# A change to a kernel

A Trainium2 kernel in raw Bass. Each change is traced through the code before it is run; then its result is given, and at the end why.

## The inputs

From the reference program:

~~~python
D_MODEL = 1024
BATCH = 1
SEQ = 512
DEPTH = 2
HEAD_DIM = 64
BLOCK = 128
EPS = 1e-6
FOX_HEADS = 4
MLA_HEADS = 4
MLA_Q_RANK = 256
MLA_KV_RANK = 128
MLA_NOPE_DIM = 64
MLA_ROPE_DIM = 32
MLA_V_DIM = 64
ROPE_THETA = 10000.0
SWA_HEADS = 4
SWA_KV_HEADS = 2
WINDOW = 128
DSA_HEADS = 4
DSA_IDX_HEADS = 8
DSA_IDX_DIM = 32
DSA_TOPK_MAX = 256
N_ALIBI = SWA_HEADS + DSA_HEADS
N_EXPERTS = 16
N_GROUPS = 4
EXPERTS_PER_GROUP = N_EXPERTS // N_GROUPS
TOP_K_EXPERTS = 2
D_EXPERT = 256
IN_SIZES = (
    FOX_HEADS * HEAD_DIM, FOX_HEADS * HEAD_DIM, FOX_HEADS * HEAD_DIM, FOX_HEADS,
    MLA_Q_RANK, MLA_KV_RANK, MLA_ROPE_DIM,
    SWA_HEADS * HEAD_DIM, SWA_KV_HEADS * HEAD_DIM, SWA_KV_HEADS * HEAD_DIM,
    DSA_HEADS * HEAD_DIM, HEAD_DIM, HEAD_DIM,
    DSA_IDX_HEADS * DSA_IDX_DIM, DSA_IDX_DIM, DSA_IDX_HEADS,
)
N_IN = sum(IN_SIZES)
D_MIX = FOX_HEADS * HEAD_DIM + MLA_HEADS * MLA_V_DIM + SWA_HEADS * HEAD_DIM + DSA_HEADS * HEAD_DIM
def setup_inputs(seed: int = 0) -> dict:
    key = jax.random.key(seed)
    ks = jax.random.split(key, 24)
    f32 = jnp.float32
    nrm = lambda k, shape, s: jax.random.normal(k, shape, f32) * s
    D = D_MODEL
    return {
        'x': nrm(ks[0], (BATCH, SEQ, D), 1.0),
        'c': nrm(ks[1], (BATCH, D), 1.0),
        'w_ada': nrm(ks[2], (DEPTH, D, 6 * D), 0.5 * D ** -0.5),
        'b_ada': nrm(ks[3], (DEPTH, 6 * D), 0.02),
        'g_norm1': 1.0 + nrm(ks[4], (DEPTH, D), 0.02),
        'w_in': nrm(ks[5], (DEPTH, D, N_IN), D ** -0.5),
        'b_forget': 1.0 + nrm(ks[6], (DEPTH, FOX_HEADS), 0.1),
        'g_q_mla': 1.0 + nrm(ks[7], (DEPTH, MLA_Q_RANK), 0.02),
        'w_q_up': nrm(ks[8], (DEPTH, MLA_Q_RANK, MLA_HEADS * (MLA_NOPE_DIM + MLA_ROPE_DIM)), MLA_Q_RANK ** -0.5),
        'g_kv_mla': 1.0 + nrm(ks[9], (DEPTH, MLA_KV_RANK), 0.02),
        'w_kv_up': nrm(ks[10], (DEPTH, MLA_KV_RANK, MLA_HEADS * (MLA_NOPE_DIM + MLA_V_DIM)), MLA_KV_RANK ** -0.5),
        'sinks': nrm(ks[11], (DEPTH, SWA_HEADS), 0.5),
        'w_out': nrm(ks[12], (DEPTH, D_MIX, D), D_MIX ** -0.5),
        'g_norm2': 1.0 + nrm(ks[13], (DEPTH, D), 0.02),
        'w_router': nrm(ks[14], (D, N_EXPERTS), D ** -0.5),
        'b_router': nrm(ks[15], (N_EXPERTS,), 0.01),
        'w_gate': nrm(ks[16], (DEPTH, N_EXPERTS, D, D_EXPERT), D ** -0.5),
        'w_up': nrm(ks[17], (DEPTH, N_EXPERTS, D, D_EXPERT), D ** -0.5),
        'w_down': nrm(ks[18], (DEPTH, N_EXPERTS, D_EXPERT, D), D_EXPERT ** -0.5),
        'g_final': 1.0 + nrm(ks[19], (D,), 0.02),
    }
def setup_inputs(seed=0):
    import zlib
    import numpy as np
    out = dict(_drawn_inputs(seed))
    spreads = {}
    factors = {'g_norm1': 2.819,
     'b_forget': 3.225,
     'g_q_mla': 8.0,
     'g_kv_mla': 4.598,
     'g_final': 8.053,
     'sinks': 8.0}
    for name, (base, spread) in spreads.items():
        noise = np.random.default_rng([zlib.crc32(name.encode()), seed]).standard_normal(out[name].shape)
        drawn = base * np.exp(spread * noise) if base else spread * noise
        out[name] = __import__('jax').numpy.asarray(drawn.astype(out[name].dtype))
    for name, factor in factors.items():
        out[name] = (out[name] * factor).astype(out[name].dtype)
    return out
~~~

## The kernel

This version passes the check below. Parts that the changes do not touch are left out, as marked.

~~~python
import concourse.bass as bass
from concourse import mybir
import math
import numpy as np
F32 = mybir.dt.float32
I32 = mybir.dt.int32
ALU = mybir.AluOpType
ACT = mybir.ActivationFunctionType
AX = mybir.AxisListType
P = 128
SEQ, D, DEPTH = 512, 1024, 2
TT = SEQ // P
KT = D // P
HD = 64
# ... lines 15 to 18 left out
NOPE, ROPE = 64, 32
# ... lines 20 to 32 left out
ROUNDS = 3
# ... lines 34 to 36 left out
FORCED, FIRST = 4, 2
SLOTS_OF = 5
STEPS = [("L", 0, (3, 4)), ("L", 1, (0, 1)), ("H", 4, (2,)), ("H", 5, (3,)), ("H", 6, (4,)), ("L", 2, (0, 1)), ("H", 7, (2,)),
         ("H", 8, (3,)), ("L", 3, (4, 0)), ("H", 9, (1,)), ("H", 10, (2,))]
LOOP_TILE, LOOP_SLOT = 11, 3
STATIC = len(STEPS)
TILES = STATIC + 1
LOOP_AT = STATIC - 1
LAST = STATIC - 1
LAST_TILE = STEPS[LAST][1]
# ... lines 47 to 56 stand in the diff
    return list(zip([tile + 4] if kind == "H" else [2 * tile, 2 * tile + 1], slots))
USERS = {q: [(r, e) for r in range(STATIC) for e, at in experts_of(r) if at == q] for q in range(SLOTS_OF)}
USERS[LOOP_SLOT] = USERS[LOOP_SLOT] + [(STATIC, NE - 1)]
def landings(t):
    return 16 * ((t + 1) // 2)
def nth_use(r, q):
    return [n for n, _ in USERS[q]].index(r) + 1
GROUPS = "ABCD"
UNITS = [(g, i, h) for g in GROUPS for i in range(TT) for h in range(HEADS)]
QUADS = [(g, i) for g in GROUPS for i in range(TT)]
# ... lines 67 to 77 left out
def plan(l):
# ... lines 79 to 112 left out
    if l < DEPTH - 1:
# ... lines 114 to 141 left out
def trunk(nc, x_in, c_in, w_ada, b_ada, g_norm1, w_in, b_forget, g_q_mla, w_q_up, g_kv_mla, w_kv_up, sinks,
# ... lines 143 to 148 left out
    tok = sb("tok", TT, D)
# ... lines 150 to 175 left out
    bada = sb("bada", P)
# ... lines 177 to 186 left out
    rstd = small[:, 20:24]
# ... lines 188 to 203 left out
    iota, before, token1 = route[:, 0:P], route[:, P:2 * P], route[:, 2 * P:2 * P + 2 * TT]
# ... lines 205 to 220 left out
    latent = tok[:, :, :].rearrange("p i n -> p (i n)")
# ... lines 222 to 231 left out
    late = tok[:, :, :].rearrange("p i n -> p (i n)")
# ... lines 233 to 246 left out
    last_sel, gate_diag = tflat[:, 0:SEQ], tflat[:, SEQ:SEQ + len(ON_PE) * P]
    norm_diag = pflat[:, 0:SEQ]
    junk = tflat[:, D:D + 512]
    kept_gate, last_ids, last_slot = tiny[:, 96:104], tiny[:, 104:108], tiny[:, 108:110]
    freed = shared[:, 2 * D + 6144:2 * D + 2 * 6144].rearrange("p (a n) -> p a n", n=D)
    choice = [[tok[:, 0, :], tok[:, 1, :]]] + [[freed[:, 2 * i, :], freed[:, 2 * i + 1, :]] for i in range(TT - 1)]
    final_gain = wbuf[:, 0:D]
    first_sel = pflat[:, 0:SEQ].rearrange("p (i n) -> p i n", i=TT)
    forced_at = selmask[:, 704:704 + TT * FIRST].rearrange("p (i e) -> p i e", e=FIRST)
    xg, ysb = [tok[:, s, :] for s in range(2)], [tok[:, 2 + s, :] for s in range(2)]
    xgT = [hT[:, 2 * s:2 * s + 2, :].rearrange("p a n -> p (a n)") for s in range(2)]
    key, unsorted, order, place, base, wide, excess, jump = [selmask[:, 512 + 16 * n:528 + 16 * n] for n in range(8)]
    beyond = selmask[:, 640:704].rearrange("p (e n) -> p e n", n=4)
    hidt = pflat[:, D:D + 256]
    sg = [tflat[:, D + 256 * s:D + 256 * (s + 1)] for s in range(2)]
    hid = [tflat[:, D + 512 + 256 * s:D + 512 + 256 * (s + 1)] for s in range(2)]
    mod_rows = nc.dram_tensor("mod_rows", [3, D], F32, kind="Internal").ap()
    norm_rows2 = nc.dram_tensor("norm_rows2", [SEQ, D], F32, kind="Internal").ap()
    y_rows = nc.dram_tensor("y_rows", [MAX_TILES * P, D], F32, kind="Internal").ap()
    banks = [nc.alloc_psum_tensor(f"bank{n}", [P, 512], F32) for n in range(8)]
    sem = nc.alloc_semaphore
    consts_landed, consts_set = sem("consts_landed"), sem("consts_set")
# ... lines 269 to 275 stand in the diff
    first_squares, first_root = sem("first_squares"), sem("first_root")
    first_rows = sem("first_rows")
    fin_rows = sem("fin_rows")
    norm1_landed, scale1_ready = sem("norm1_landed"), sem("scale1_ready")
    small_landed, nsink_ready = sem("small_landed"), sem("nsink_ready")
    ada_landed, ada_used = [sem(f"ada_landed{n}") for n in range(ADA_SLOTS)], sem("ada_used")
    row_ready, sum_used = sem("row_ready"), sem("sum_used")
    win_landed = [sem(f"win_landed{n}") for n in range(len(CHUNKS))]
    rope_landed, wout_landed = sem("rope_landed"), sem("wout_landed")
    psum_filled, act_drained, dve_drained = sem("psum_filled"), sem("act_drained"), sem("dve_drained")
    dve_step, act_step = sem("dve_step"), sem("act_step")
    parts_filled, root_ready, xhat_ready = sem("parts_filled"), sem("root_ready"), sem("xhat_ready")
# ... lines 288 to 301 left out
    choice_landed = [sem(f"choice_landed{n}") for n in range(TT)]
    combined = sem("combined")
    both = range(2)
    gu_landed = [[sem(f"gu_landed{l}{n}") for n in range(SLOTS_OF)] for l in range(DEPTH)]
    d_landed = [[sem(f"d_landed{l}{n}") for n in range(SLOTS_OF)] for l in range(DEPTH)]
    hidt_filled, hidt_ready = [[sem(f"{n}{l}") for l in range(DEPTH)] for n in ("hidt_filled", "hidt_ready")]
    idx_ready, y_cleared = [sem(f"idx_ready{l}") for l in range(DEPTH)], sem("y_cleared")
    xg_landed = [[sem(f"xg_landed{l}{n}") for n in both] for l in range(DEPTH)]
    xt_filled, xt_act, xt_dve = [[sem(f"{n}{l}") for l in range(DEPTH)] for n in ("xt_filled", "xt_act", "xt_dve")]
    gu_filled, silu_ready, hidden_ready = [[sem(f"{n}{l}") for l in range(DEPTH)] for n in ("gu_filled", "silu_ready", "hidden_ready")]
    down_filled, y_taken = [[sem(f"{n}{l}") for l in range(DEPTH)] for n in ("down_filled", "y_taken")]
    y_stored = [[sem(f"y_stored{l}{n}") for n in both] for l in range(DEPTH)]
# ... lines 314 to 320 stand in the diff
    index = {(l, name): n for n, (l, name, _) in enumerate(jobs)}
    drainer = {(l, name): engine for l, name, engine in jobs}
    ordinal, count, count_of = {}, {"act": 0, "dve": 0}, []
    for l, name, engine in jobs:
        count[engine] += 1
        ordinal[l, name] = count[engine]
        count_of = count_of[0:l] + [dict(count)]
    RING = 6
    now = [0]
# ... lines 330 to 363 left out
        return eng.value_load(turns_i[0:1, 0:1], min_val=1, max_val=OTHERS)
    CONSTS, SMALLS = 4, 18 + 2
    totals = {norm1_landed: 16, scale1_ready: 1, scale2_ready: 1, small_landed: SMALLS * 16, ada_used: ROUNDS * KT,
              row_ready: ROUNDS, sum_used: ROUNDS, rows_landed: 5 * 16, ranked: 1,
              rope_landed: 32, wout_landed: 16,
              parts_filled: TT + 1, parts_copied: TT + 1, root_ready: 2 * TT, xhat_ready: TT, relu_used: 3 * IDX_HEADS, topk_done: 3,
              cq_squared: 3, latents_ready: 1, krope_ready: 2 + HEADS, qrope_ready: 1, nsink_ready: 1,
              forget_ready: 1, softplus_ready: 1, shares_ready: len(QUADS),
              probs_ready: len(UNITS), o_filled: len(QUADS), o_drained: len(QUADS),
# ... lines 373 to 379 stand in the diff
        totals[landed] = 16
    for landed in ada_landed:
        totals[landed] = SLOT_OF.count(ada_landed.index(landed)) * 16
    totals[mod2_stored], totals[mod2_landed] = 48, 48
    totals[narrow_landed] = (len(INDEX_PARTS) - 1) * 16
    def need(eng, signal, n):
        eng.wait_ge(signal, now[0] * totals[signal] + n)
    with nc.Block() as block:
        @block.gpsimd
        def _(pool):
# ... lines 390 to 395 left out
            for l in range(DEPTH):
# ... lines 397 to 408 left out
                for h in range(HEADS):
                    nc.gpsimd.tensor_tensor(kBr[32 * h:32 * h + 32, :], krT[0:32, :], krS[0:32, :], ALU.add).then_inc(krope_ready, 1)
# ... lines 411 to 426 left out
                pool.wait_ge(y_cleared, 16 * (OTHERS + 1))
                need(pool, kept_ready, 2)
                pool.wait_ge(y_stored[l][1], 16 * (LOOP_AT // 2))
                pool.wait_ge(y_stored[l][0], turns * 16 + 16 * (LOOP_AT // 2))
                pool.sem_inc(pool_passed, 1)
                pool.wait_ge(xt_act[l], turns + TILES)
                pool.sem_inc(pool_passed, 1)
                for i in range(TT):
                    for c in range(2):
# ... lines 436 to 446 stand in the diff
            step = [0]
            def link(ins):
                step[0] += 1
                ins.then_inc(act_step, 1)
                act.wait_ge(act_step, step[0])
            def norm_root(i, squares, roots, n):
                nc.scalar.activation(tok[:, i, :], x[:, i, :], ACT.Square, accum_out=ss[:, i:i + 1]).then_inc(squares, 1)
                act.wait_ge(squares, n)
                nc.scalar.activation(rstd[:, i:i + 1], ss[:, i:i + 1], ACT.Sqrt, bias=epsc, scale=1.0 / D).then_inc(roots, 1)
            def half_squares(i, m, out, to):
                return nc.scalar.activation(to, x[:, i, m * 512:(m + 1) * 512], ACT.Square, accum_out=out[:, i:i + 1])
            def drain(name, *moves):
                wait_filled(act, name)
                for dst, src in moves:
                    last = nc.scalar.activation(dst, src, ACT.Copy)
                last.then_inc(act_drained, 1)
            def drain_pair(name, dst, m):
# ... lines 464 to 470 stand in the diff
            for l in range(DEPTH):
                now[0] = l
                need(act, scale1_ready, 1)
                for k in range(1, KT, 2):
                    wait_filled(act, ("h1", k))
                    nc.scalar.activation(hT[:, k, :], bank(("h1", k))[:, :], ACT.Identity,
                                         bias=modT[:, k:k + 1], scale=scaleT[:, k:k + 1]).then_inc(act_drained, 1)
                def relus(i, first):
                    for h in range(first, first + 4):
# ... lines 480 to 503 left out
                nc.scalar.activation(nsink, sinkb, ACT.Copy, scale=-1.0).then_inc(nsink_ready, 1)
                link(nc.scalar.activation(nbfg, bfg, ACT.Copy, scale=-1.0))
# ... lines 506 to 509 left out
                for name, dst, r in (("ssq", rq, QR), ("ssk", rk, KVR)):
                    wait_filled(act, name)
                    nc.scalar.activation(dst, bank(name)[:, :], ACT.Sqrt, bias=epsc, scale=1.0 / r).then_inc(act_drained, 1)
# ... lines 513 to 519 left out
                nc.scalar.activation(positive, z, ACT.Relu, bias=nbfg, scale=-1.0).then_inc(act_drained, 1)
                link(nc.scalar.activation(softplus, softplus, ACT.Exp, scale=-1.0))
# ... lines 522 to 535 left out
                def exps(u):
# ... lines 537 to 540 left out
                    nc.scalar.activation(t, t, ACT.Exp, bias=nmax[:, u:u + 1], scale=-1.0,
# ... lines 542 to 545 left out
                def keep_shares(q):
# ... lines 547 to 549 left out
                    nc.scalar.activation(share_of[q % 2], bank(("R", q))[:, 0:2 * P], ACT.Copy).then_inc(act_drained, 1)
# ... lines 551 to 567 left out
                def modulate2(dst, src, k):
                    return nc.scalar.activation(dst, src, ACT.Identity, bias=mod2[:, 1, k:k + 1], scale=mod2[:, 0, k:k + 1])
                def first_half(i, to):
                    link(half_squares(i, 0, half_ss, to))
                    link(nc.scalar.activation(half_bias[:, i:i + 1], half_ss[:, i:i + 1], ACT.Identity, bias=epsc, scale=1.0 / D))
                def second_half(i, to):
                    link(half_squares(i, 1, ss, to))
                    nc.scalar.activation(rstd[:, i:i + 1], ss[:, i:i + 1], ACT.Sqrt, bias=half_bias[:, i:i + 1],
                                         scale=1.0 / D).then_inc(root_ready, 1)
                def x_turned(i):
                    drain(("h2", i, 0), (hT[:, 0:4, i * P:(i + 1) * P], bank(("h2", i, 0))[:, :].rearrange("p (k n) -> p k n", k=4)))
                def copy_parts(name, n, at):
                    need(act, parts_filled, n)
                    nc.scalar.activation(parts[at], bank(name)[:, 0:P], ACT.Copy).then_inc(parts_copied, 1)
                copy_parts("rbias", 1, TT)
                for i in range(TT):
                    need(act, x_added, 2 * i + 1)
                    first_half(i, tok[:, i, 0:512])
# ... lines 586 to 591 left out
                    second_half(i, tok[:, i, 512:D])
# ... lines 593 to 629 left out
                    if r + 2 < TILES:
                        turned(r % 2, 2 * (r + 2) + 1)
                    store_tile(r)
                turns = turns_of(act)
                with act.Fori(0, turns) as j:
                    silu(0, j + (LOOP_AT + 1))
                    turned(0, j * 2 + (2 * TILES + 1))
                    act.wait_ge(y_taken[l], j * 2 + (2 * LOOP_AT + 2))
                    act.sem_inc(act_passed, 1)
                    store(bass.ds(j * P + LOOP_TILE * P, P), 0)
# ... lines 640 to 648 stand in the diff
            def link(ins):
                step[0] += 1
                ins.then_inc(dve_step, 1)
                dve.wait_ge(dve_step, step[0])
            def norm_rows(i, n, after, ready, roots):
                dve.wait_ge(roots, n)
                after(nc.vector.reciprocal(rstd[:, i:i + 1], rstd[:, i:i + 1]))
                nc.vector.tensor_scalar(tok[:, i, :], x[:, i, :], rstd[:, i:i + 1], None, ALU.mult).then_inc(ready, 1)
            def scale1():
                nc.vector.scalar_tensor_tensor(out=scaleT[:, 0:8], in0=modT[:, 8:16], scalar=1.0, in1=vecT[:, 0:8],
                                               op0=ALU.add, op1=ALU.mult).then_inc(scale1_ready, 1)
            def rank(dst, src, tmp):
                full = [P, src.shape[1], 4, 4]
                tmp = tmp.rearrange("p (g j) -> p g j", j=16).rearrange("p g (a b) -> p g a b", b=4)
                mine, other = src.unsqueeze(3).to_broadcast(full), src.unsqueeze(2).to_broadcast(full)
                link(nc.vector.tensor_tensor(tmp, other, mine, ALU.subtract))
# ... lines 665 to 671 stand in the diff
                norm_rows(i, i + 1, link, first_rows, first_root)
            def ada_step(b):
                need(dve, ada_landed[SLOT_OF[b]], 16 * (SLOT_OF[0:b].count(SLOT_OF[b]) + 1))
                total, k = ada_sum[b // KT], b % KT
                if k == 0:
                    nc.vector.tensor_scalar(total, ada_slot(b), cact[:, 0:1], None, ALU.mult).then_inc(ada_used, 1)
                else:
                    need(dve, ada_used, b)
                    nc.vector.scalar_tensor_tensor(out=total, in0=ada_slot(b), scalar=cact[:, k:k + 1], in1=total,
                                                   op0=ALU.mult, op1=ALU.add).then_inc(ada_used, 1)
# ... lines 682 to 684 left out
            def add_bias(at, turned, first):
                return nc.vector.tensor_tensor(modT[:, at:at + 16].rearrange("p (n j) -> p j n", j=4),
                                               turned.rearrange("p (j n r) -> p j n r", j=4, r=32)[:, :, :, 0],
                                               biasT[:, first:first + 16].rearrange("p (n j) -> p j n", j=4), ALU.add)
# ... lines 689 to 701 left out
            for l in range(DEPTH):
                now[0] = l
                need(dve, scale1_ready, 1)
                for k in range(0, KT, 2):
                    wait_filled(dve, ("h1", k))
                    nc.vector.tensor_scalar(hT[:, k, :], bank(("h1", k))[:, :], scaleT[:, k:k + 1], modT[:, k:k + 1],
                                            ALU.mult, ALU.add).then_inc(dve_drained, 1)
# ... lines 709 to 714 left out
                def index_sums(i, first):
                    sc = score[:, 0:P * (i + 1)]
                    for h in range(first, first + 4):
# ... lines 718 to 722 left out
                        else:
                            nc.vector.scalar_tensor_tensor(out=sc, in0=r, scalar=wi[:, i, h:h + 1], in1=sc,
                                                           op0=ALU.mult, op1=ALU.add).then_inc(relu_used, 1)
                        need(dve, relu_used, n + 1)
                def top(i):
                    at, w = P * (i * (i + 1) // 2 - 1), P * (i + 1)
                    sc = score[:, 0:w]
                    link(nc.vector.tensor_tensor(sc[:, i * P:w], sc[:, i * P:w], causal[:, SEQ - P:SEQ], ALU.add))
# ... lines 731 to 738 left out
                dve.wait_ge(consts_landed, CONSTS * 16)
# ... lines 740 to 752 left out
                link(nc.vector.reciprocal(rq, rq))
                link(nc.vector.reciprocal(rk, rk))
# ... lines 755 to 763 left out
                nc.vector.tensor_tensor_scan(decay, softplus, positive, 0.0, ALU.add, ALU.add).then_inc(forget_ready, 1)
# ... lines 765 to 772 left out
                nc.vector.tensor_tensor(qBr, rope1, rope2, ALU.add).then_inc(qrope_ready, 1)
                def scores(u):
# ... lines 775 to 785 left out
                    scale = (NOPE + ROPE) ** -0.5 if g == "B" else HD ** -0.5
                    wait_filled(dve, ("S", u))
                    nc.vector.tensor_tensor_reduce(t[:, 0:n], bank(("S", u))[:, 0:n], mask, -scale,
                                                   nsink[:, h:h + 1] if g == "C" else BIG, ALU.add, ALU.min,
# ... lines 790 to 805 left out
                nc.vector.scalar_tensor_tensor(out=scaleT[:, 8:16], in0=modT[:, 32:40], scalar=1.0, in1=vecT[:, 8:16],
                                               op0=ALU.add, op1=ALU.mult).then_inc(scale2_ready, 1)
# ... lines 808 to 815 left out
                for q, quad in enumerate(QUADS):
# ... lines 817 to 821 left out
                    if q % TT == TT - 1 and l < DEPTH - 1:
                        ada_step(2 * KT + q // TT)
                    need(dve, probs_ready, HEADS * (q + 1))
                    nc.vector.reciprocal(rsd[q % 2], sums[:, q * HEADS:(q + 1) * HEADS]).then_inc(shares_ready, 1)
# ... lines 826 to 838 left out
                def root(i):
                    need(dve, root_ready, i + 1)
                    link(nc.vector.reciprocal(rstd[:, i:i + 1], rstd[:, i:i + 1]))
                def logits(i):
                    wait_filled(dve, ("router", i))
                    nc.vector.scalar_tensor_tensor(out=rout[:, 6, i * NE:(i + 1) * NE], in0=bank(("router", i))[:, P:P + NE],
                                                   scalar=rstd[:, i:i + 1], in1=rbias[:, :], op0=ALU.mult, op1=ALU.add)\
# ... lines 846 to 848 left out
                def rows2(i):
                    nc.vector.tensor_scalar(tok[:, i, :].rearrange("p (k q) -> p q k", k=KT), x[:, i, :].rearrange("p (q k) -> p q k", k=KT),
                                            rstd[:, i:i + 1], None, ALU.mult).then_inc(rows2_ready, 1)
                def modulate2(dst, src, k):
                    return nc.vector.tensor_scalar(dst, src, mod2[:, 0, k:k + 1], mod2[:, 1, k:k + 1], ALU.mult, ALU.add)
                for i in range(TT):
                    for m in range(2):
# ... lines 856 to 864 left out
                        nc.vector.tensor_tensor(xs, xs, tring[:, n % 2, :], ALU.add).then_inc(x_added, 1)
                        if m == 0 and i < TT - 1 and l < DEPTH - 1:
# ... lines 867 to 882 left out
                    if i == 1 and l < DEPTH - 1:
# ... lines 884 to 889 left out
                link(nc.vector.tensor_tensor(r[1].rearrange("p (i e) -> p i e", e=NE), r[0].rearrange("p (i e) -> p i e", e=NE),
                                             brt.unsqueeze(1).to_broadcast([P, TT, NE]), ALU.add))
                rank(quads(r[2]), quads(r[1]), selmask[:, 0:256])
                link(nc.vector.scalar_tensor_tensor(out=r[3], in0=r[2], scalar=2.0, in1=r[1], op0=ALU.is_lt, op1=ALU.mult))
                link(nc.vector.tensor_reduce(r[4][:, 0:16], quads(r[3]), AX.X, ALU.add))
# ... lines 895 to 900 left out
                nc.vector.tensor_tensor(r[7], mk[:, 0, :], mk[:, 1, :], ALU.add).then_inc(chosen, 1)
                def of_choice(dst, src):
                    for c in range(2):
                        link(nc.vector.tensor_tensor(prod[:, c, :], mk[:, c, :], src, ALU.mult))
                    link(nc.vector.tensor_reduce(dst, prod.rearrange("p c (i e) -> p (c i) e", e=NE), AX.X, ALU.add))
                gates, den = tiny[:, 0:8], tiny[:, 8:12]
                of_choice(gates, r[0])
                link(nc.vector.tensor_tensor(den, gates[:, 0:TT], gates[:, TT:2 * TT], ALU.add))
                link(nc.vector.reciprocal(den, den))
                link(nc.vector.tensor_tensor(gates[:, 0:TT], gates[:, 0:TT], den, ALU.mult))
                nc.vector.tensor_tensor(gates[:, TT:2 * TT], gates[:, TT:2 * TT], den, ALU.mult).then_inc(gates_ready, 1)
                if l < DEPTH - 1:
# ... lines 913 to 916 left out
                link(nc.vector.scalar_tensor_tensor(out=forced_at, in0=by_expert(bank("pos")[:, 0:64]), scalar=1.0, in1=by_expert(r[7]),
                                                    op0=ALU.add, op1=ALU.mult))
# ... lines 919 to 924 left out
                if l < DEPTH - 1:
                    mod_drain(2)
                more, upto, first = tiny[:, 16:32], tiny[:, 32:48], tiny[:, 48:64]
                link(nc.vector.scalar_tensor_tensor(out=key, in0=cnt, scalar=-float(NE), in1=number, op0=ALU.mult, op1=ALU.add))
# ... lines 929 to 937 left out
                link(nc.vector.tensor_reduce(place, greater, AX.X, ALU.add))
                nc.vector.scalar_tensor_tensor(out=base, in0=place, scalar=8.0, in1=place, op0=ALU.max, op1=ALU.add)
# ... lines 940 to 944 left out
                link(nc.vector.tensor_reduce(more, beyond, AX.X, ALU.add))
                link(nc.vector.tensor_tensor_scan(upto, ones[:, 0:NE], more, 0.0, ALU.mult, ALU.add))
                link(nc.vector.tensor_tensor(first, upto, more, ALU.subtract))
                link(nc.vector.tensor_scalar(first, first, 2.0, float(2 * TILES + 7), ALU.mult, ALU.add))
                link(nc.vector.tensor_tensor(first, first, base, ALU.subtract))
                link(nc.vector.scalar_tensor_tensor(out=jump, in0=wide, scalar=-1.0 / HALF, in1=first, op0=ALU.mult, op1=ALU.add))
# ... lines 951 to 955 left out
                link(nc.vector.tensor_tensor(four(rowf), four(rowf), over(base), ALU.add))
                link(nc.vector.scalar_tensor_tensor(out=rowf, in0=rowf, scalar=float(HALF), in1=pos, op0=ALU.mult, op1=ALU.add))
                rows = tiny[:, 64:72]
                of_choice(rows, rowf)
                link(nc.vector.tensor_scalar(row_of, rows, -8.0 * HALF, None, ALU.add))
# ... lines 961 to 984 left out
                link(nc.vector.tensor_reduce(tiny[:, 88:88 + OTHERS], ends, AX.X, ALU.add))
# ... lines 986 to 988 left out
                nc.vector.tensor_scalar(turns_i, upto[:, NE - 1:NE], 1.0, None, ALU.add).then_inc(routed, 1)
                link(nc.vector.tensor_scalar(kept_gate, tiny[:, 72:80], float(LAST_TILE), None, ALU.not_equal))
                nc.vector.scalar_tensor_tensor(out=kept_row, in0=rows, scalar=-8.0 * HALF, in1=kept_gate,
                                               op0=ALU.add, op1=ALU.mult).then_inc(kept_ready, 1)
                nc.vector.tensor_tensor(kept_gate, kept_gate, gates, ALU.mult).then_inc(kept_ready, 1)
                wait_filled(dve, "inv")
                nc.vector.tensor_scalar(token_of, inverted[:, 0:MAX_TILES], -1.0, 0.0, ALU.add, ALU.max)\
                    .then_inc(tokens_ready, 1)
                nc.vector.tensor_scalar(last_slot[:, 0:1], inverted[:, LAST_TILE:LAST_TILE + 1], -1.0, None, ALU.add)
# ... lines 998 to 1006 left out
                def spread_plan():
                    wait_drained(dve, "inv")
                    link(nc.vector.tensor_scalar(last_ids, multiples, -1.0, last_slot[:, 0:1], ALU.mult, ALU.add))
# ... lines 1010 to 1012 left out
                    need(dve, kept_ready, 2)
                    for n, (i, c) in enumerate(ON_PE):
                        last = nc.vector.tensor_scalar(gate_diag[:, n * P:(n + 1) * P], ident[:, :],
                                                       kept_gate[:, c * TT + i:c * TT + i + 1], None, ALU.mult)
# ... lines 1017 to 1034 left out
                with dve.Fori(0, turns) as j:
                    hidden(0, j + (LOOP_AT + 1))
                    turned(0, j * 2 + (2 * TILES + 2))
                    dve.wait_ge(y_stored[l][0], j * 16 + 16 * (LOOP_AT // 2))
                    dve.sem_inc(dve_passed, 1)
                    output(0, j * 2 + (2 * LOOP_AT + 1))
                need(dve, last_silu, 1)
                nc.vector.tensor_tensor(hid[1], banks[3][:, 256:512], sg[1], ALU.mult).then_inc(last_hidden, 1)
                dve.wait_ge(y_stored[l][1], 16 * (LOOP_AT // 2))
                for m in range(2):
# ... lines 1045 to 1067 stand in the diff
                    else:
                        dve.wait_ge(consts_landed, (CONSTS + 1) * 16)
                        nc.vector.scalar_tensor_tensor(out=tok[:, i, :], in0=x[:, i, :], scalar=rstd[:, i:i + 1],
# ... lines 1071 to 1085 stand in the diff
                if l < DEPTH - 1:
                    wait_drained(dve, ("mod", 2))
                    dve.wait_ge(norm1_landed, (l + 2) * 16)
                    scale1()
        @block.tensor
        def _(pe):
            def mm(dst, lhsT, rhs, first=True, last=True):
                return nc.tensor.matmul(dst, lhsT, rhs, start=first, stop=last)
            def features(name, rows, w, rhs, kt):
                wait_bank(pe, name)
# ... lines 1096 to 1105 left out
            def turn_rows(name, k):
                turn(name, [(bank(name)[:, i * P:(i + 1) * P], tok[:, i, k * P:(k + 1) * P], P) for i in range(TT)])
# ... lines 1108 to 1113 left out
                last.then_inc(sum_used, 1)
            def turn_mods(r):
                need(pe, row_ready, r + 1)
                turn(("mod", r), [(bank(("mod", r))[:, j * P:(j + 1) * P], ada_row[:, j * P:(j + 1) * P], P) for j in range(4)])
            now[0] = 0
            pe.wait_ge(crep_ready, 1)
            for k in range(KT):
                pe.wait_ge(first_ada_landed[k], 16)
                for n in range(4):
                    last = mm(banks[6][32 * n:32 * n + 32, :], crep[:, k, :], first_slot(k)[:, n * 512:(n + 1) * 512],
# ... lines 1124 to 1131 stand in the diff
                        turn_rows(("h1", m), m)
            pe.wait_ge(first_row_ready, 1)
            pe.wait_ge(first_bias_ready, 1)
            for j in range(4):
                last = nc.tensor.transpose(banks[7][:, j * P:(j + 1) * P], ada_row[:, j * P:(j + 1) * P], ident[:, :])
            last.then_inc(first_rows_turned, 1)
            pe.wait_ge(consts_set, 5)
            for l in range(DEPTH):
                now[0] = l
                if l == 0:
                    for k in range(RING, KT):
                        turn_rows(("h1", k), k)
# ... lines 1144 to 1149 stand in the diff
                            last = norm_turn(k, i)
                            if i == TT - 1:
                                last.then_inc(psum_filled, 1)
                    for k in range(RING, KT):
                        wait_bank(pe, ("h1", k))
                        for i in range(TT):
                            last = norm_turn(k, i)
                        last.then_inc(psum_filled, 1)
                need(pe, win_landed[0], 16)
                wait_bank(pe, ("qi", 0))
# ... lines 1160 to 1186 left out
                turn("bias", [(bank("bias")[:, 0:48], bada[0:48, :], 48)])
# ... lines 1188 to 1362 left out
                if l < DEPTH - 1:
# ... lines 1364 to 1374 left out
                if l < DEPTH - 1:
                    turn_mods(2)
                need(pe, first_sel_ready, 1)
                for half in range(2):
                    for k in range(4):
                        at = (4 * half + k) * P
                        for i in range(TT):
                            last = mm(banks[6 + half][:, k * P:(k + 1) * P], tok[:, i, at:at + P], first_sel[:, i, :], i == 0, i == TT - 1)
# ... lines 1383 to 1491 left out
                for m in range(2):
                    for f in range(2):
                        last = mm(banks[6 + m][:, :], hid[1][:, f * P:(f + 1) * P], d[:, f, m * 512:(m + 1) * 512], f == 0, f == 1)
                    last.then_inc(last_filled, 1)
                need(pe, last_ready, 1)
                plan_of = {key: [n for n, (i, c) in enumerate(ON_PE) if i == key[0]] for key in BACK}
                def from_last(i, m):
                    need(pe, last_y, m + 1 if BACK_BANK[m][i] < 6 else 2)
                    last = mm(banks[BACK_BANK[m][i]][:, :], last_sel[:, i * P:(i + 1) * P], ysb[1][:, m * 512:(m + 1) * 512],
                              True, not plan_of[i, m])
                    if not plan_of[i, m]:
                        last.then_inc(spread_back, 1)
                def from_choices(i, m):
                    need(pe, choice_landed[i], 32)
                    for n in plan_of[i, m]:
                        last = mm(banks[BACK_BANK[m][i]][:, :], gate_diag[:, n * P:(n + 1) * P],
                                  choice[i][ON_PE[n][1]][:, m * 512:(m + 1) * 512], False, n == plan_of[i, m][-1])
                    last.then_inc(spread_back, 1)
                for i, m in BACK[0:4]:
                    from_last(i, m)
# ... lines 1512 to 1520 stand in the diff
                return b_ada[bass.ds(l, 1)].rearrange("a (r n) -> (a r) n", n=P)[first:last, :]
            def layer(l, t):
                return t[bass.ds(l, 1)]
            def flat(l, t, pattern, **kw):
                return layer(l, t).rearrange(pattern, **kw)
            def load_columns(l, n):
                columns, at = flat(l, w_in, "a (k p) n -> p (a k) n", p=P), 0
                for first, cols in INDEX_PARTS if n == 0 else [(CHUNK_AT[n], CHUNKS[n][1])]:
                    sp.dma_start(slot(n, CHUNKS[n][1])[:, :, at:at + cols], columns[:, :, first:first + cols],
# ... lines 1530 to 1534 left out
            def load_small(l):
                wq = flat(l, w_q_up, "a (k p) (h e) -> p (a k) h e", p=P, h=HEADS)
                wkv = flat(l, w_kv_up, "a p (h b e) -> p (a h) b e", h=HEADS, b=2)
                sp.dma_start(bada[0:32, :], flat_bias(l, 2 * D // P, 48)).then_inc(small_landed, 16)
                sp.dma_start(bada[32:48, :], flat_bias(min(l + 1, DEPTH - 1), 0, 16)).then_inc(small_landed, 16)
# ... lines 1540 to 1549 left out
                                 wq[:, k, :, NOPE:]).then_inc(small_landed, 16)
                    for a in range(2):
                        sp.dma_start(wq_s[:, k, :].rearrange("p (h b e) -> p h b e", h=HEADS, b=2)[:, :, a, :],
                                     wq[:, k, :, NOPE + 16 * (1 - a):NOPE + 16 * (2 - a)],
                                     allow_slow_non_contiguous=True).then_inc(small_landed, 16)
                sp.dma_start(wk_n[:, :].rearrange("p (h e) -> p h e", h=HEADS), wkv[:, :, 0, :]).then_inc(small_landed, 16)
                sp.dma_start(wk_v[:, :].rearrange("p (h e) -> p h e", h=HEADS), wkv[:, :, 1, :]).then_inc(small_landed, 16)
            sp.dma_start(cT, c_in.rearrange("b (k p) -> p (b k)", p=P), allow_slow_non_contiguous=True).then_inc(c_landed, 16)
            def load_first_ada(k):
                sp.dma_start(first_slot(k), w_ada[0:1].rearrange("a k n -> (a k) n")[k * P:(k + 1) * P, 0:2 * D])\
# ... lines 1560 to 1566 stand in the diff
            load_columns(0, 0)
            def load_constants(late):
                for dst, src in [[(route[:, :], k_route), (causal[:, :], k_causal)],
                                 [(wr[:, :, 0:NE], w_router.rearrange("(k p) e -> p k e", p=P)),
                                  (brt, b_router.rearrange("(a e) -> a e", a=1).partition_broadcast(P))]][late]:
                    sp.dma_start(dst, src, allow_slow_non_contiguous=True).then_inc(consts_landed, 16)
            def load_rows():
                sp.dma_start(windowh, k_window).then_inc(rows_landed, 16)
                for h in range(HEADS):
                    sp.dma_start(alibi[32 * h:32 * h + 1, :], k_rows[h:h + 1, :]).then_inc(rows_landed, 16)
            sp.wait_ge(first_used, 2)
            for l in range(DEPTH):
# ... lines 1579 to 1590 left out
                for landed in choice_landed if l else []:
                    sp.wait_ge(landed, l * totals[landed])
# ... lines 1593 to 1635 left out
                if l < DEPTH - 1:
# ... lines 1637 to 1647 left out
                if l < DEPTH - 1:
# ... lines 1649 to 1654 left out
                if l < DEPTH - 1:
# ... lines 1656 to 1659 left out
                def store_rows(i):
                    need(sp, rows2_ready, i + 1)
                    sp.dma_start(norm_rows2[i * P:(i + 1) * P, :], tok[:, i, :]).then_inc(rows2_stored, 16)
                for i in range(TT - 1):
                    store_rows(i)
                if l < DEPTH - 1:
# ... lines 1666 to 1695 left out
                with sp.Fori(0, turns) as j:
                    e = sp.value_load(expert_of[0:1, bass.ds(j + (NE - 1), 1)], min_val=0, max_val=NE - 1)
                    after = sp.value_load(free_after_i[0:1, bass.ds(j, 1)], min_val=1, max_val=STATIC + OTHERS)
                    sp.wait_ge(gu_filled[l], after)
                    sp.sem_inc(sp_passed, 1)
                    load_gu(e, LOOP_SLOT)
                    sp.wait_ge(down_filled[l], after * 2)
                    sp.sem_inc(sp_passed, 1)
                    load_d(e, LOOP_SLOT)
                sp.wait_ge(down_filled[l], 2 * LOOP_AT)
# ... lines 1706 to 1713 stand in the diff
        "sinks", "w_out", "g_norm2", "w_router", "b_router", "w_gate", "w_up", "w_down", "g_final"]
def kernel(**inputs):
    import concourse.bacc as _bacc
    from concourse.bass_utils import run_bass_kernel_spmd as _run
    nc = _bacc.Bacc("TRN2", target_bir_lowering=False, num_devices=1)
    arrays, args = {}, []
    given = {name: np.ascontiguousarray(inputs[name]) for name in _INS}
    given.update(constants())
    for name, a in given.items():
        arrays[f"in_{name}"] = a
# ... lines 1724 to 1728 left out
~~~

## The check

Each version is built for the chip and then run in the instruction-level simulator with its race detector on. The run must end, and the outputs must be finite and agree with the reference within bounds. A version can fail by a data race, a semaphore race, a deadlock, NaN or inf, wrong values, a read of memory that it has not written, or a refusal by the build. The simulator fills memory that was never written with NaN and refuses most reads of bytes that still belong to an earlier tile. The race detector takes semaphore waits and drains, with what follows from them, as order. Queue order serves between TensorE's matmuls and transposes, except in the row-tile case below; on another engine it does not order a compute instruction's write after an earlier compute instruction's read, whatever the distance. It also counts as data races, when nothing orders them, two engines on one PSUM bank and 32-partition quadrant, reads included; two matmuls from different row tiles of one tiling mode into one bank and quadrant; and two Pool instructions in which different Q7 cores both read or both write the same 16 partitions, the cores being counted from each operand's start partition. A wait on an engine's compute instruction covers its earlier compute instructions. Most reads of SBUF or PSUM bytes last written under another tensor's name are refused, padding included.

## Change 1, to the kernel above

~~~diff
--- before.py
+++ after.py
@@ -47,10 +47,12 @@
 OTHERS = 8
 MAX_TILES = TILES + OTHERS
 COLUMNS = MAX_TILES + 1
-ON_PE = [(2, 1), (TT - 1, 0), (TT - 1, 1)]
-BACK = [(0, 0), (1, 0), (0, 1), (1, 1), (2, 0), (2, 1), (3, 0), (3, 1)]
+ON_PE = [(2, 0), (2, 1)]
+ON_POOL = TT - 1
+GAINED = 2
+BACK = [(0, 0), (1, 0), (0, 1), (1, 1), (3, 0), (3, 1), (2, 0), (2, 1)]
 BACK_BANK = [[0, 1, 2, 6], [3, 4, 5, 7]]
-SUMS = [(0, 0), (1, 0), (0, 1), (1, 1), (2, 0), (2, 1), (3, 0), (3, 1)]
+SUMS = [(i, m) for i in range(4) for m in range(2)]
 LIGHT = [r for r, (kind, _, _) in enumerate(STEPS) if kind == "L"]
 def experts_of(r):
     kind, tile, slots = STEPS[r]
@@ -269,7 +271,7 @@
     stored = sem("stored")
     rows_landed, shares_ready = sem("rows_landed"), sem("shares_ready")
     c_landed, c_ready, first_bias_ready = sem("c_landed"), sem("c_ready"), sem("first_bias_ready")
-    first_ada_landed, first_bada_landed = [sem(f"first_ada_landed{n}") for n in range(KT)], sem("first_bada_landed")
+    first_ada_landed = [sem(f"first_ada_landed{n}") for n in range(KT)]
     x_landed, crep_ready = sem("x_landed"), sem("crep_ready")
     first_row_ready, first_rows_turned = sem("first_row_ready"), sem("first_rows_turned")
     first_used, first_turned = sem("first_used"), sem("first_turned")
@@ -314,7 +316,7 @@
     tokens_ready, kept_ready, last_ready = sem("tokens_ready"), sem("kept_ready"), sem("last_ready")
     last_gu_filled, last_silu, last_hidden = sem("last_gu_filled"), sem("last_silu"), sem("last_hidden")
     last_filled, last_y, spread_back = sem("last_filled"), sem("last_y"), sem("spread_back")
-    choices_added = sem("choices_added")
+    choice_scaled, pool_added, gained, fin_act = sem("choice_scaled"), sem("pool_added"), sem("gained"), sem("fin_act")
     first_sel_ready = sem("first_sel_ready")
     sp_passed, pool_passed, dve_passed, pe_passed, act_passed = [sem(f"{e}_passed") for e in ("sp", "pool", "dve", "pe", "act")]
     jobs = [(l, name, engine) for l in range(DEPTH) for name, engine in plan(l)]
@@ -373,7 +375,7 @@
               diag_ready: 1, wrs_ready: 1, logits_ready: TT, scores_ready: 1, x_added: 2 * TT, gates_ready: 1, rows2_ready: TT,
               rows2_stored: 16 * TT, chosen: 1, onehots_ready: 1, routed: 1, first_sel_ready: 1, combined: 2 * TT,
               tokens_ready: 1, kept_ready: 2, last_ready: 1, last_gu_filled: 1, last_silu: 1, last_hidden: 1,
-              last_filled: 2, last_y: 2, spread_back: 2 * TT, choices_added: 2 * TT - len(ON_PE)}
+              last_filled: 2, last_y: 2, spread_back: 2 * TT, pool_added: 2, choice_scaled: 2}
     for landed in choice_landed:
         totals[landed] = 32
     for landed in win_landed:
@@ -436,11 +438,20 @@
                         pool.indirect_dma_start(choice[i][c], None, y_rows,
                                                 bass.IndirectOffsetOnAxis(ap=kept_row[:, c * TT + i:c * TT + i + 1], axis=0))\
                             .then_inc(choice_landed[i], 16)
+                for c in range(2):
+                    need(pool, choice_scaled, c + 1)
+                    nc.gpsimd.tensor_tensor(x[:, ON_POOL, :], x[:, ON_POOL, :], choice[ON_POOL][c], ALU.add).then_inc(pool_added, 1)
+                    need(pool, pool_added, c + 1)
                 pool.wait_ge(xg_landed[l][1], landings(TILES - 1))
                 pool.wait_ge(xg_landed[l][0], turns * 16 + landings(TILES - 2))
                 pool.sem_inc(pool_passed, 1)
                 for landed in choice_landed:
                     need(pool, landed, 32)
+                if l == DEPTH - 1:
+                    pool.wait_ge(consts_landed, (CONSTS + 1) * 16)
+                    for i in range(GAINED):
+                        need(pool, combined, 2 * i + 2)
+                        nc.gpsimd.tensor_tensor(tok[:, i, :], x[:, i, :], final_gain, ALU.mult).then_inc(gained, 1)
                 need(pool, combined, 2 * TT)
         @block.scalar
         def _(act):
@@ -464,7 +475,7 @@
                 drain(name, (dst[:, m, :], bank(name)[:, :]))
             act.wait_ge(c_landed, 16)
             nc.scalar.activation(cact, cT, ACT.Silu).then_inc(c_ready, 1)
-            act.wait_ge(x_landed, 2 * 16)
+            act.wait_ge(x_landed, 3 * 16)
             act.wait_ge(consts_set, 5)
             for i in range(TT):
                 norm_root(i, first_squares, first_root, i + 1)
@@ -640,9 +651,18 @@
                 need(act, last_gu_filled, 1)
                 nc.scalar.activation(sg[1], banks[3][:, 0:256], ACT.Silu).then_inc(last_silu, 1)
                 nc.scalar.activation(table_warm, epsc, ACT.Sqrt)
+                need(act, kept_ready, 2)
+                need(act, choice_landed[ON_POOL], 32)
+                for c in range(2):
+                    nc.scalar.activation(choice[ON_POOL][c], choice[ON_POOL][c], ACT.Copy,
+                                         scale=kept_gate[:, c * TT + ON_POOL:c * TT + ON_POOL + 1]).then_inc(choice_scaled, 1)
                 for n, (i, m) in enumerate(SUMS):
                     need(act, combined, n + 1)
                     (second_half if m else first_half)(i, junk)
+                    if l == DEPTH - 1 and (i, m) in ((2, 1), (3, 1)):
+                        act.wait_ge(gained, i - 1)
+                        act.wait_ge(xhat_ready, l * TT + i - 1)
+                        nc.scalar.activation(tok[:, i - 2, :], tok[:, i - 2, :], ACT.Copy, scale=rstd[:, i - 2:i - 1]).then_inc(fin_act, 1)
         @block.vector
         def _(dve):
             step = [0]
@@ -665,7 +685,7 @@
                 link(nc.vector.tensor_tensor(tmp, tmp, at_tie.unsqueeze(1).to_broadcast(full), ALU.is_gt))
                 link(nc.vector.tensor_reduce(dst, tmp, AX.X, ALU.add))
             dve.wait_ge(c_ready, 1)
-            dve.wait_ge(x_landed, 2 * 16)
+            dve.wait_ge(x_landed, 3 * 16)
             nc.vector.tensor_reduce(collect[:, :], ident[:, :].rearrange("p (j a e) -> p a e j", j=4, a=2)[:, 0], AX.X, ALU.add)
             nc.vector.tensor_copy(crep, cact.unsqueeze(2).to_broadcast([P, KT, 32])).then_inc(crep_ready, 1)
             for i in range(TT):
@@ -1045,23 +1065,26 @@
                     need(dve, last_filled, m + 1)
                     nc.vector.tensor_tensor(ysb[1][:, m * 512:(m + 1) * 512], banks[6 + m][:, :],
                                             gtB[:, m * 512:(m + 1) * 512], ALU.mult).then_inc(last_y, 1)
-                added = [0]
                 def add_choices(i):
                     need(dve, choice_landed[i], 32)
                     for c in range(2):
-                        if (i, c) not in ON_PE:
-                            added[0] += 1
-                            nc.vector.scalar_tensor_tensor(out=x[:, i, :], in0=choice[i][c],
-                                                           scalar=kept_gate[:, c * TT + i:c * TT + i + 1],
-                                                           in1=x[:, i, :], op0=ALU.mult, op1=ALU.add).then_inc(choices_added, 1)
-                            need(dve, choices_added, added[0])
+                        if (i, c) not in ON_PE and i != ON_POOL:
+                            link(nc.vector.scalar_tensor_tensor(out=x[:, i, :], in0=choice[i][c],
+                                                                scalar=kept_gate[:, c * TT + i:c * TT + i + 1],
+                                                                in1=x[:, i, :], op0=ALU.mult, op1=ALU.add))
                 def add_last(n, i, m):
                     need(dve, spread_back, BACK.index((i, m)) + 1)
+                    if i == ON_POOL:
+                        need(dve, pool_added, 2)
                     xs = x[:, i, m * 512:(m + 1) * 512]
                     nc.vector.tensor_tensor(xs, banks[BACK_BANK[m][i]][:, :], xs, ALU.add).then_inc(combined, 1)
                 def normed(i):
                     dve.wait_ge(root_ready, l * totals[root_ready] + TT + i + 1)
-                    link(nc.vector.reciprocal(rstd[:, i:i + 1], rstd[:, i:i + 1]))
+                    root_of = nc.vector.reciprocal(rstd[:, i:i + 1], rstd[:, i:i + 1])
+                    if l == DEPTH - 1 and i < GAINED:
+                        root_of.then_inc(xhat_ready, 1)
+                        return
+                    link(root_of)
                     if l < DEPTH - 1:
                         nc.vector.tensor_scalar(norm_diag[:, i * P:(i + 1) * P], ident[:, :], rstd[:, i:i + 1], None, ALU.mult)\
                             .then_inc(xhat_ready, 1)
@@ -1071,15 +1094,14 @@
                                                        in1=final_gain, op0=ALU.mult, op1=ALU.mult).then_inc(fin_rows, 1)
                 add_choices(0)
                 add_last(0, 0, 0)
+                add_last(1, 0, 1)
                 add_choices(1)
-                for n in range(1, 4):
-                    add_last(n, *SUMS[n])
-                add_choices(2)
-                for n in range(4, 6):
-                    add_last(n, *SUMS[n])
+                add_last(2, 1, 0)
+                add_last(3, 1, 1)
                 normed(0)
+                add_last(4, 2, 0)
                 normed(1)
-                for n in range(6, 8):
+                for n in range(5, 8):
                     add_last(n, *SUMS[n])
                 normed(2)
                 normed(3)
@@ -1124,8 +1146,7 @@
                               k == 0, k == KT - 1)
                 last.then_inc(first_used, 1)
                 if k == 2:
-                    pe.wait_ge(x_landed, 2 * 16)
-                    pe.wait_ge(first_bada_landed, 16)
+                    pe.wait_ge(x_landed, 3 * 16)
                     nc.tensor.transpose(banks[7][:, 0:16], bada[0:16, :], ident[0:16, 0:16]).then_inc(first_turned, 1)
                     pe.wait_ge(first_rows, TT)
                     for m in range(RING):
@@ -1144,6 +1165,7 @@
                 else:
                     for k in range(RING):
                         wait_bank(pe, ("h1", k))
+                    pe.wait_ge(combined, (l - 1) * totals[combined] + 2 * (TT - 1))
                     for i in range(TT):
                         pe.wait_ge(xhat_ready, (l - 1) * TT + i + 1)
                         for k in range(RING):
@@ -1512,9 +1534,8 @@
                 for i in range(2, TT):
                     for m in range(2):
                         from_last(i, m)
-                for i in range(2, TT):
-                    for m in range(2):
-                        from_choices(i, m)
+                for m in range(2):
+                    from_choices(2, m)
         @block.sync
         def _(sp):
             def flat_bias(l, first, last):
@@ -1560,7 +1581,7 @@
                     .then_inc(first_ada_landed[k], 16)
             sp.dma_start(x[:, :, :], x_in.rearrange("b (i p) d -> p (b i) d", p=P)).then_inc(x_landed, 16)
             sp.dma_start(ident[:, :], k_ident).then_inc(x_landed, 16)
-            sp.dma_start(bada[0:16, :], flat_bias(0, 0, 16)).then_inc(first_bada_landed, 16)
+            sp.dma_start(bada[0:16, :], flat_bias(0, 0, 16)).then_inc(x_landed, 16)
             load_norm1(0)
             for k in range(KT):
                 load_first_ada(k)
@@ -1706,8 +1727,8 @@
                 if l < DEPTH - 1:
                     load_columns(l + 1, 0)
             sp.dma_start(final_gain, g_final.rearrange("(a n) -> a n", a=1).partition_broadcast(P)).then_inc(consts_landed, 16)
-            for i in range(TT):
-                sp.wait_ge(fin_rows, i + 1)
+            for i, signal, n in ((0, fin_act, 1), (2, fin_rows, 1), (1, fin_act, 2), (3, fin_rows, 2)):
+                sp.wait_ge(signal, n)
                 sp.dma_start(out.rearrange("b (i p) d -> p (b i) d", p=P)[:, i, :], tok[:, i, :]).then_inc(stored, 16)
             sp.wait_ge(stored, 16 * TT)
 _INS = ["x", "c", "w_ada", "b_ada", "g_norm1", "w_in", "b_forget", "g_q_mla", "w_q_up", "g_kv_mla", "w_kv_up",
~~~

### Trace

1. The diff, in order.
 - Tables: `ON_PE` is [(2,0),(2,1)], and `ON_POOL` 3 and `GAINED` 2 are new. `BACK` puts (3,m) ahead of (2,m). `SUMS` keeps its order.
 - Semaphores: `first_bada_landed` and `choices_added` go. `choice_scaled`, `pool_added`, `gained` and `fin_act` come, with totals of 2 for the first two.
 - Pool: adds both choices of tile 3 into x. In the last layer it also writes x*gain into tok[0] and tok[1].
 - ScalarE: waits for `x_landed` 48, scales choice[3] in place, and in the last layer scales tok[0] and tok[1] by rstd.
 - VectorE: `add_choices` uses `link`, skips tile 2 through `ON_PE` and tile 3 through `ON_POOL`; `normed` returns early for i<2 in the last layer; the adds are reordered.
 - TensorE: one `x_landed` wait, a new `combined` wait, and `from_choices` for tile 2 only.
 - SP: bada increments `x_landed`; the output stores wait on two signals.

2. Start-up. Three DMAs (x, ident, bada) each add 16 to `x_landed`. ScalarE, VectorE and TensorE all wait for 3*16 = 48, the full sum, so no partial count can satisfy a wait. The bada transpose keeps its cover.

3. `spread_back` against `BACK`. `plan_of` gives [] for tiles 0, 1, 3 and [0,1] for tile 2. TensorE issues (0,0),(1,0),(0,1),(1,1), giving 1..4. It then issues (2,0) and (2,1) with no increment, (3,0) and (3,1) giving 5 and 6, and `from_choices(2,0)` and `(2,1)` giving 7 and 8. VectorE needs `BACK.index + 1`: (3,0) 5, (3,1) 6, (2,0) 7, (2,1) 8. All agree.
 Tile 2's groups sit in banks 2 and 5, start with first=True and end at n=1. No other group opens there in between. Banks 6 and 7 for tile 3 wait for `last_y` 2, so VectorE has finished reading the down product.

4. `gate_diag` is tflat[512:768]. `for n, (i, c) in enumerate(ON_PE)` fills blocks 0 and 1, with gate columns 2 and 6. `from_choices` reads blocks 0 and 1 with choice[2][0] and choice[2][1]. Each choice of tile 2 is added once, and VectorE adds none of them.

5. Tile 3's choices. Do the bytes exist when ScalarE scales them? It waits for `choice_landed[3]` 32 and `kept_ready` 2, and the second `kept_ready` increment is the final gate product. Columns are c*4+3 = 3 and 7, both written. Pool waits for `choice_scaled` c+1, adds into x[:,3,:], then waits for its own `pool_added` c+1 before the second add. VectorE waits for `pool_added` 2 before `add_last` on tile 3. Layer 1 adds base 2 to both semaphores, matching the totals. All operands are SBUF, so Pool may use them.
 Could earlier readers of x[3] still be running? ScalarE's squares precede its scaling in its queue, and VectorE's `rows2` precedes `kept_ready`. Both are covered by waits on later instructions of those engines. Closed.

6. Deadlock through Pool. It now waits for `choice_scaled` before its final `xg_landed` waits and its last `pool_passed`. ScalarE reaches the scaling after its loop, `last_gu_filled`, `kept_ready` and the gathers, which Pool issued earlier. None of those printed waits needs the last `pool_passed`. No reader of `pool_passed` is printed.

7. VectorE and ScalarE together at the end: VectorE runs adds 0,1,2,3, `normed(0)`, add 4, `normed(1)`, adds 5,6,7, `normed(2)`, `normed(3)`. ScalarE at n=1 needs `combined` 2 and gives the root for tile 0; n=3 needs 4 and gives tile 1's. `normed(0)` and `normed(1)` therefore have their roots without later adds. At n=5 ScalarE needs `combined` 6, which follows `normed(1)`. At n=7 it needs 8, issued before `normed(2)`. No cycle.
 In `add_choices` each write to x passes through `link`, which waits on its own count before the next op reads x. The counter is static and these calls sit outside the Fori, so the numbers hold.

8. Early `normed(0)` at layer 0. It now comes at `combined` 4, not 6, so `xhat_ready` 1 no longer implies that banks 2 and 5 were read. Can the next layer's h1 matmuls hit them? The added `pe.wait_ge(combined, (l - 1) * totals[combined] + 2 * (TT - 1))` waits for 6 at l=1, meaning adds (0..2, m) are done, which empties banks 0-5. Banks 6 and 7 would be next used after the loop over i, whose last trip needs `xhat_ready` 4; that follows `combined` 8. Closed. `norm_diag` block 0 overwrites pflat[0:128], whose printed reader `first_sel` belongs to an earlier phase of TensorE; hidt starts at D.

9. Last layer, tiles 0 and 1. tok[0] and tok[1] are choice[0][0] and choice[0][1]. Does Pool overwrite them before VectorE reads them? Its i=0 write needs `combined` 2, after both linked adds of tile 0; the gathers are covered by the `choice_landed` waits. `final_gain` is covered by `consts_landed` 80. x[0] is final at 2 and x[1] at 4.
 ScalarE at (2,1) waits for `gained` 1 and `xhat_ready` 4+1 = 5; at (3,1) for 2 and 6. Layer 0 gave four, and `normed(0)` and `normed(1)` give 5 and 6. Their reciprocals are attached to those increments, so rstd is inverted when read. The result is x*gain*rstd, as wanted.
 `fin_rows` counts tiles 2 and 3 as 1 and 2, `fin_act` tiles 0 and 1 as 1 and 2. SP's list matches. `normed(3)` writes tok[3] = ysb[1] after `combined` 8, hence after TensorE's last read.

10. Next-layer reuse of `freed`. choice[3] is now touched by ScalarE and Pool, but both finish before `pool_added` 2 and so before `combined` 7. kept_gate has the same cover, since VectorE passed `pool_added` before rewriting it. Which exact signal SP waits for before refilling that region lies in left-out lines; a full `combined` wait would cover it. The `choice_landed` waits of this layer on Pool, ScalarE, VectorE and TensorE all precede Pool's `combined` 8 wait, so later increments are ordered after them.

11. Legality. ACT.Copy with a [P,1] scale fits the affine form that the Trainium skill's "ScalarE: Activation LUTs" page gives, with scale as a per-partition pointer. The semaphore count rises by a net two.

12. Weighing: every printed count and cover agrees. The riskiest new access is the earlier reuse of banks 2 and 5 by the next layer's h1, closed by the `combined` 6 wait. What remains is the unseen SP wait on `freed`. A pass is forecast.

Verdict before the run: it passes the check (chance of passing: 82 in 100).

### Result

The version passed the check. It also gave the right result on a Trainium2 chip.

## Why change 1 passed

A near version failed with a data race:

~~~text
PsumBankConflict: PSUM bank conflict (core 0): PE WRITE(bank2) and the earlier DVE READ(bank2) both use PSUM bank 2, partitions 0-31, and nothing orders them: the earlier instruction is DVE instruction #595 and engine PE is only synchronized with DVE instructions through #594.
Prior Instruction I-2798 : DVE TensorTensor wait:S[spread_back]>=7 out=[dt.float32@x_set+2048:[[4096, 128], [1, 512]]] in=[dt.float32@bank2_set:[[512, 128], [1, 512]], dt.float32@x_set+2048:[[4096, 128], [1, 512]]] op=AluOpType.add  update:S[combined]++1
[cut]
~~~

From that version to this one:

~~~diff
--- before.py
+++ after.py
@@ -1166,4 +1166,5 @@
                     for k in range(RING):
                         wait_bank(pe, ("h1", k))
+                    pe.wait_ge(combined, (l - 1) * totals[combined] + 2 * (TT - 1))
                     for i in range(TT):
                         pe.wait_ge(xhat_ready, (l - 1) * TT + i + 1)
~~~

The risk lies in the order of VectorE's tail. Before the change `normed(0)` followed six `combined` adds. Now it follows four, so the diagonal multiply that raises `xhat_ready` in layer 0 comes before `add_last(4, 2, 0)` reads bank 2 and `add_last(5, 2, 1)` reads bank 5.

TensorE's next-layer h1 work starts tile 0 of all six `RING` features after `xhat_ready` 1. That count says nothing about the later reads.

The near version lacks only `pe.wait_ge(combined, (l - 1) * totals[combined] + 2 * (TT - 1))`. Its message names the pair: the DVE add waiting for `spread_back` 7, reading bank2 and x+2048, which is (2,0). PE is synchronized only through #594, likely the diagonal multiply just before it.

At l=1 the added line waits for 0*8 + 2*3 = 6, so the adds of tiles 0 to 2 have finished with banks 0 to 5. The loop over `i` ends on `xhat_ready` 4, which follows `combined` 8, before features 6 and 7 are turned.

The deciding rule is stated in the check: two engines on one PSUM bank and quadrant need an order, reads included. The Trainium skill's "PSUM — Partial Sum Buffer" page describes the same collision as a hardware error on trn2. The near version on a chip: not run.

The trace in hindsight. Step 8 decided it: it saw `normed(0)` move from `combined` 6 to 4 and named the added wait as the cover for banks 2 and 5.

Step 1 is false in "`SUMS` keeps its order". The old list began (0,0),(1,0),(0,1); the new one begins (0,0),(0,1),(1,0). Step 7 used the new order correctly, since `combined` 2 now completes tile 0.

Step 10 rested on left-out lines: SP's wait before refilling `freed`. The pass settles it for the simulator's check.

To carry over. When a signal is raised earlier in an engine's program, list the later reads it used to cover, here PSUM reads of banks 2 and 5, and find the wait that orders the next writer of those banks after them.
